# A change to a kernel

A Trainium2 kernel in raw Bass. Each change is traced through the code before it is run; then its result is given, and at the end why.

## The inputs

From the reference program:

~~~python
D_MODEL = 1024
BATCH = 1
SEQ = 1024
DEPTH = 1
DEC_BATCH = 8
DEC_SEQ = 1
PAST_LEN = 512
PAGE_SIZE = 128
D_MIX = D_MODEL
D_GROUP = D_MIX // 4
HEAD_DIM = D_GROUP // 4
H_FOX = D_GROUP // HEAD_DIM
H_NSA = D_GROUP // HEAD_DIM
G_NSA = 2
H_MEM = D_GROUP // HEAD_DIM
D_FOX = H_FOX * HEAD_DIM
D_NSA = H_NSA * HEAD_DIM
D_POOL = D_GROUP
D_MEMX = H_MEM * HEAD_DIM
KV_NSA = G_NSA * HEAD_DIM
POOL_WINDOWS = (2, 4, 8, 16)
N_POOL_GROUPS = len(POOL_WINDOWS)
POOL_GW = D_POOL // N_POOL_GROUPS
POOL_BUF = max(POOL_WINDOWS) - 1
N_MEM = 256
NSA_BLOCK = 64
NSA_TOPN = 16
NSA_WINDOW = 512
NSA_CMP_HID = 256
Q_BLOCK = 128
FGT_BIAS_MEAN = 3.0
RMS_EPS = 1e-6
NEG_INF = -1e30
FORCE_SCORE = 1e4
D_IN = 3 * D_FOX + H_FOX + D_NSA + 6 * KV_NSA + 3 * H_NSA + D_POOL + D_MEMX + D_MIX
kernel_name = "hymba_fox_nsa_pool_decoder_step"
F32 = jnp.float32
_drawn_inputs = setup_inputs
def setup_inputs(seed: int = 0) -> dict:
    key = jax.random.key(seed)
    k = jax.random.split(key, 24)
    n_pages = PAST_LEN // PAGE_SIZE
    n_used = DEC_BATCH * n_pages
    n_phys = n_used + max(1, n_used // 4)
    w_buf = min(NSA_WINDOW, PAST_LEN)
    def nrm(kk, shape, s=1.0):
        return s * jax.random.normal(kk, shape, F32)
    return {
        "x_prompt": nrm(k[0], (BATCH, SEQ, D_MODEL)),
        "x_sample": nrm(k[1], (DEC_BATCH, DEC_SEQ, D_MODEL)),
        "cache_fox_kv": nrm(k[2], (DEPTH, n_phys, PAGE_SIZE, 2, H_FOX, HEAD_DIM)),
        "cache_fox_lf": jax.nn.log_sigmoid(FGT_BIAS_MEAN + nrm(k[3], (DEPTH, n_phys, PAGE_SIZE, H_FOX))),
        "cache_nsa_kv": nrm(k[4], (DEPTH, n_phys, PAGE_SIZE, 4, G_NSA, HEAD_DIM)),
        "state_nsa_win": nrm(k[5], (DEPTH, DEC_BATCH, w_buf, 2, G_NSA, HEAD_DIM)),
        "state_pool": nrm(k[6], (DEPTH, DEC_BATCH, POOL_BUF, D_POOL)),
        "cache_mem_kv": nrm(k[7], (DEPTH, DEC_BATCH, N_MEM, 2, H_MEM, HEAD_DIM)),
        "page_table": jax.random.permutation(k[8], n_phys)[:n_used].reshape(DEC_BATCH, n_pages).astype(jnp.int32),
        "mem_prompt": nrm(k[9], (BATCH, N_MEM, D_MODEL)),
        "norm_g": 1.0 + nrm(k[10], (DEPTH, D_MODEL), 0.05),
        "w_in": nrm(k[11], (DEPTH, D_MODEL, D_IN), D_MODEL ** -0.5),
        "b_fgt": FGT_BIAS_MEAN + nrm(k[12], (DEPTH, H_FOX), 0.5),
        "nsa_pe": nrm(k[13], (DEPTH, 2, NSA_BLOCK, HEAD_DIM), 0.1),
        "nsa_w1": nrm(k[14], (DEPTH, 2, NSA_BLOCK * HEAD_DIM, NSA_CMP_HID), (NSA_BLOCK * HEAD_DIM) ** -0.5),
        "nsa_w2": nrm(k[15], (DEPTH, 2, NSA_CMP_HID, HEAD_DIM), (NSA_CMP_HID / 2.0) ** -0.5),
        "pool_w": nrm(k[16], (DEPTH, N_POOL_GROUPS, POOL_GW, POOL_GW), POOL_GW ** -0.5),
        "pool_scale": 1.0 + nrm(k[17], (DEPTH, D_POOL), 0.1),
        "w_mem_kv": nrm(k[18], (DEPTH, D_MODEL, 2 * D_MEMX), D_MODEL ** -0.5),
        "w_out": nrm(k[19], (DEPTH, D_MIX, D_MODEL), D_MIX ** -0.5),
        "final_g": 1.0 + nrm(k[20], (D_MODEL,), 0.05),
    }
def setup_inputs(seed=0):
    import zlib
    import numpy as np
    out = dict(_drawn_inputs(seed))
    spreads = {}
    factors = {'cache_fox_lf': 4.847, 'nsa_pe': 4.883}
    for name, (base, spread) in spreads.items():
        noise = np.random.default_rng([zlib.crc32(name.encode()), seed]).standard_normal(out[name].shape)
        drawn = base * np.exp(spread * noise) if base else spread * noise
        out[name] = jnp.asarray(drawn.astype(out[name].dtype))
    for name, factor in factors.items():
        out[name] = (out[name] * factor).astype(out[name].dtype)
    return out
~~~

## The kernel

This version passes the check below. Parts that the changes do not touch are left out, as marked.

~~~python
from contextlib import ExitStack
import concourse.bass as bass
from concourse import mybir
F32 = mybir.dt.float32
F32R = mybir.dt.float32r
BF16 = mybir.dt.bfloat16
I32 = mybir.dt.int32
ALU = mybir.AluOpType
ACT = mybir.ActivationFunctionType
AX = mybir.AxisListType
P = 128
D = 1024
KC = D // P
T = 1024
NB = 8
TT = T + NB
NQ = T // P
H = 4
DH = 64
# ... lines 20 to 22 left out
PAST = 512
NPG = PAST // P
NMEM = 256
WIN_T = 512 // P
CH = TT // 3
BLK = 64
NCB = T // BLK
SCB = PAST // BLK
# ... lines 31 to 37 left out
TILES = [("memk", 0, 0), ("memk", 1, 128), ("memv", 0, 256), ("memv", 1, 384),
# ... lines 39 to 46 left out
NT = len(TILES)
AT = {(w, j): m for m, (w, j, _) in enumerate(TILES)}
# ... lines 49 to 54 left out
def attention_units():
# ... lines 56 to 59 left out
    win = [("win", h, i, max(0, i - WIN_T), min(i, WIN_T) + 1) for i in order for h in range(H)]
# ... lines 61 to 63 left out
UNITS = MEM_U + FOX_U + NSA_U
# ... lines 65 to 67 left out
STEPS = [("item", 0), ("item", 1), ("item", 2), ("item", 3), ("project", 0), ("item", 4),
# ... lines 69 to 73 left out
         ("project", 12), ("natural", 11), ("pair", 4), ("natural", 12), ("pair", 5), ("pair", 6), ("pair", 7),
         ("attend", 1),
         ("project", 13), ("project", 14), ("natural", 13), ("compress", 0), ("project", 15), ("pair", 8), ("pair", 9),
         ("pair", 10), ("pair", 11), ("project", 16), ("natural", 15), ("pair", 12), ("pair", 13), ("pair", 14), ("pair", 15),
# ... lines 78 to 88 stand in the diff
    return g // 2
def build(nc, x_p, x_s, c_fox, c_lf, c_nsa, st_win, st_pool, c_mem, ptab, mem_p, norm_g, w_in, b_f, pe_, w1,
          w2, pool_w, pool_s, w_mem, w_out, fin_g,
          y_p, y_s, o_foxkv, o_lf, o_nsakv, o_nsawin, o_pool, o_memkv, o_foxkv_s, o_lf_s, o_nsakv_s, o_win_s,
          o_pool_s):
    with ExitStack() as ctx:
        def sb(name, shape, dt=F32):
            return ctx.enter_context(nc.sbuf_tensor(name, shape, dt))
        def sem(name):
            return ctx.enter_context(nc.semaphore(name))
        ctx.enter_context(nc.allow_non_contiguous_dma(reason="small strided rows"))
        HH = sb("HH", [P, KC * TT], F32R)
        HL = sb("HL", [P, KC * TT], F32R)
        WR = sb("WR", [P, 2, KC, P])
        WH = sb("WH", [P, 2, KC, P], F32R)
        WL = sb("WL", [P, 2, KC, P], F32R)
        AUG = sb("AUG", [P, 8, TT])
        XT = sb("XT", [P, TT])
        NAT = sb("NAT", [P, NQ * 512])
        VW = sb("VW", [P, NQ * P])
        KW = sb("KW", [P, 4 * P])
        PP = sb("PP", [P, 4 * 1024])
        OB = sb("OB", [P, 4096 + NJ * (R_ALL + 1)])
# ... lines 112 to 125 left out
        VS = sb("VS", [P, 8, NB])
        KCa = sb("KCa", [DH + 2, 2, NCB])
        KCs = sb("KCs", [P, NB * SCB])
        VCP = sb("VCP", [96, 2 * P])
        VCs = VCP[0:NB * SCB, 0:P]
# ... lines 131 to 144 left out
        oTs = VS
# ... lines 146 to 148 left out
        hh = HH[:, 0:KC * TT].rearrange("p (k t) -> p k t", k=KC)
        hl = HL[:, 0:KC * TT].rearrange("p (k t) -> p k t", k=KC)
        woh = HH[:, 0:KC * D].rearrange("p (k t) -> p k t", k=KC)
        wol = HL[:, 0:KC * D].rearrange("p (k t) -> p k t", k=KC)
# ... lines 153 to 173 left out
        PS = ctx.enter_context(nc.psum_tensor("PS", [P, 8, 512], F32))
        def bk(i):
            return PS[:, i, :]
# ... lines 177 to 179 left out
        gf = NAT[:, 2048:3072]
# ... lines 181 to 207 left out
        s_hi = sem("s_hi")
        s_lo = sem("s_lo")
        s_w = [sem(f"s_w{i}") for i in range(2)]
# ... lines 211 to 216 stand in the diff
        s_TD = sem("s_TD")
        s_fA = sem("s_fA")
        s_fD = sem("s_fD")
# ... lines 220 to 236 left out
        s_st = sem("s_st")
# ... lines 238 to 248 left out
        s_kv = [sem(f"s_kv{i}") for i in range(4)]
        s_lfp = sem("s_lfp")
        s_sd = sem("s_sd")
        s_sS = sem("s_sS")
        s_vr = sem("s_vr")
        s_oT = sem("s_oT")
        s_g = sem("s_g")
# ... lines 256 to 258 left out
        s_y1 = sem("s_y1")
# ... lines 260 to 262 left out
        s_xf = [sem(f"s_xf{i}") for i in range(2)]
# ... lines 264 to 272 left out
        s_sx = sem("s_sx")
        s_se = sem("s_se")
        s_px = sem("s_px")
        s_gf = sem("s_gf")
        ring = PP[:, :].rearrange("p (s c) -> p s c", s=4)
        KTA = NAT[:, 0:1024].rearrange("p (s c) -> p s c", s=2)
# ... lines 279 to 285 left out
        PTs = NAT[:, 3360:3872].rearrange("p (g r) -> p g r", g=NPG)
        PTn = NAT[0:NB, 3872:4000]
        PTc = NAT[0:NB * SCB, 4000:4032]
        VNEW = VW[0:NB, :]
        KNEW = KW[64:64 + NB, :]
# ... lines 291 to 294 left out
        BIAS = XT[:, 0:PAST + 1]
        OT0 = 4096 + 4096
        X = OB[:, OT0:OT0 + PAST + 1]
        poolp = OB[0:15, OT0 + 520:OT0 + 776]
# ... lines 299 to 304 stand in the diff
        def _(pe):
            mm, tr = nc.tensor.matmul, nc.tensor.transpose
            nA, nD = [0], [0]
# ... lines 308 to 312 left out
            def job_d():
                if nD[0]:
                    pe.wait_ge(s_fD, nD[0])
                nD[0] += 1
                return bk(7)
            def jobs_taken():
                pe.wait_ge(s_fA, nA[0])
                pe.wait_ge(s_fD, nD[0])
# ... lines 321 to 334 left out
            def passes(out, lhs, rhs, k):
                mm(out, lhs[0], rhs[0], start=(k == 0), stop=False)
                mm(out, lhs[0], rhs[1], start=False, stop=False)
                return mm(out, lhs[1], rhs[0], start=False, stop=(k == KC - 1))
            def project(m):
                what = TILES[m][0]
                s = m % 2
                pe.wait_ge(s_split, m + 1)
                if m >= 2:
                    pe.wait_ge(s_eva, m - 1)
# ... lines 345 to 349 left out
                else:
                    for c in range(3):
                        for k in range(KC):
                            t = slice(c * CH, (c + 1) * CH)
# ... lines 354 to 359 stand in the diff
            def natural(m):
                what = TILES[m][0]
                taken(m)
                halves = {"memk": ((0,), (1,)), "memv": ((0,), (1,)), "kw": ((4, 5), (6, 7))}.get(
# ... lines 364 to 532 left out
            def pool_last(j):
# ... lines 534 to 536 left out
            def pool_map(j):
# ... lines 538 to 546 left out
            def sample_new():
# ... lines 548 to 556 left out
            JOBS = [("A", 0, [(pg, 0) for pg in range(4)]), ("D", 0, [(pg, 1) for pg in range(4)]),
# ... lines 558 to 560 left out
            def keys_t(b, jn):
                side, br, blocks = JOBS[jn]
                width = 256 if br in (0, 3) else P
                pe.wait_ge(s_kv[br], (64 if br in (0, 1) else 16) * (b + 1))
                out = job_a() if side == "A" else job_d()
                for n, (pg, a) in enumerate(blocks):
                    last = tr(out[:, n * P:(n + 1) * P], ring[:, br, pg * width + a * P:pg * width + a * P + P],
                              ident[:, :])
                last.then_inc(s_TA if side == "A" else s_TD, 1)
            def key_scores(b, jn):
                side, br, _ = JOBS[jn]
                n = (3 if side == "A" else 2) * b + NTH[jn]
                if side == "A":
                    pe.wait_ge(s_fA, mark["K"][0] + n + 1)
                else:
                    pe.wait_ge(s_fD, mark["K"][1] + n + 1)
                kt = (KTA if side == "A" else KTD)[:, n % 2, :]
                rows = slice(32 * br, 32 * br + 32)
                if br == 0:
                    a = jn
                    last = mm(PS[rows, 0, :], QZF[:, a, b, :], kt, start=(b == 0 and a == 0),
                              stop=(b == NB - 1 and a == 1))
                elif br == 3:
                    for a in range(2):
                        last = mm(PS[rows, 0, 0:256], QZM[:, a, b, :], kt[:, a * 256:(a + 1) * 256],
                                  start=(b == 0 and a == 0), stop=(b == NB - 1 and a == 1))
                else:
                    last = mm(PS[rows, 0, :], QZN[:, b, :], kt, start=(b == 0), stop=(b == NB - 1))
# ... lines 589 to 603 stand in the diff
                           stop=(b == NB - 1 and a == 1))
                for b in range(NB):
                    mm(PS[32:64, 4, 0:1], QZN[:, b, :], KNS[:, b:b + 1], start=(b == 0), stop=(b == NB - 1))
                for b in range(NB):
                    mm(PS[64:96, 4, 0:1], QZN[:, b, :], KNW[:, b:b + 1], start=(b == 0), stop=(b == NB - 1))
                for b in range(NB):
                    last = mm(PS[0:32, 5, 0:SCB], QZN[:, b, :], KCs[:, b * SCB:(b + 1) * SCB], start=(b == 0),
# ... lines 611 to 616 stand in the diff
                    last = tr(out[:, pg * P:(pg + 1) * P], X[:, pg * P:(pg + 1) * P], ident[:, :])
                last.then_inc(s_TA, 1)
                out = job_d()
                tr(out[0:NB, 0:P], XN8[:, :], ident[:, :])
                tr(out[0:NB * SCB, P:P + 32], XC[0:32, 16:16 + NB * SCB], ident[0:32, 0:32]).then_inc(s_TD, 1)
                pe.wait_ge(s_psd, 1)
                out = job_a()
                for j in range(2):
# ... lines 625 to 672 stand in the diff
                    s = t % 2
                    for half in range(2):
                        for k in range(KC):
# ... lines 676 to 732 left out
        def _(act):
            act1 = nc.scalar.activation
            nA, own = [0], [0]
            def link(ins):
                own[0] += 1
                ins.then_inc(s_a, 1)
                act.wait_ge(s_a, own[0])
            def job():
                nA[0] += 1
                act.wait_ge(s_TA, nA[0])
                return bk(6)
            def done(ins):
                ins.then_inc(s_fA, 1)
            def copy(out, in_, scale=None):
                if scale is None:
                    return act1(out, in_, ACT.Copy)
                return act1(out, in_, ACT.Copy, scale=scale)
# ... lines 750 to 759 left out
            def hi(i):
# ... lines 761 to 763 left out
                dst = mth[:, :, i * P:(i + 1) * P] if i < 2 else hh[:, :, (i - 2) * P:(i - 2) * P + rows]
                copy(dst, src).then_inc(s_hi, 1)
            def take(m):
                what, j, _ = TILES[m]
                s = m % 2
                act.wait_ge(s_proj, m + 1)
# ... lines 770 to 772 left out
                if what == "gate":
                    act.wait_ge(s_TD, mark["natural", 3][1])
                    copy(cut(XT[0:16, :]), PS[0:16, 3 * s:3 * s + 3, 0:CH]).then_inc(s_eva, 1)
                elif what == "z":
                    act1(cut(AUG[:, j, :]), PS[:, 3 * s:3 * s + 3, 0:CH], ACT.Silu).then_inc(s_eva, 1)
                elif what == "memk":
                    copy(AUG[0:DH, 4 + 2 * j, 0:NMEM], bk(4 + s)[0:DH, 0:NMEM]).then_inc(s_eva, 1)
                elif what == "memv":
# ... lines 781 to 783 left out
                    copy(XT[0:DH, 0:NMEM], bk(4 + s)[0:DH, 0:NMEM]).then_inc(s_eva, 1)
                elif what in QNI:
                    copy(QNs[:, QNI[what] + 2 * j, :], news, SCALE)
                    copy(cut(AUG[0:DH, 2 * j, :]), src, SCALE).then_inc(s_eva, 1)
                elif what in KNI:
                    slot = {"foxk": 4 + 2 * j, "ks": 4, "kw": 6}[what]
                    copy(KNs[:, KNI[what] + 2 * j, :], news)
                    copy(cut(AUG[0:DH, slot, :]), src).then_inc(s_eva, 1)
                else:
                    copy(VS[0:DH, VSI[what, j], :], news)
                    if what == "pool":
                        copy(cut(PP[0:DH, j * 1056 + 15:j * 1056 + 15 + TT]), src).then_inc(s_eva, 1)
# ... lines 796 to 801 stand in the diff
                nat_free(act, m)
                n = {"memk": 1, "memv": 1, "kw": 2}.get(what, 4)
                dst, c = nat_place(what, j)
                copy(dst[:, 0:n, c:c + P], out[:, 0:n * P].rearrange("p (t c) -> p t c", c=P)).then_inc(s_fA, 1)
            def attend(u0, u1):
                for u in [u0, u0 + 1] + list(range(u0 + 2, u1 + 2)):
# ... lines 808 to 816 left out
                    if u0 <= v < u1:
                        for g in range(G0[v], G0[v + 1]):
                            if g % 2:
# ... lines 820 to 825 left out
                                copy(PP[:, o:o + n * P], bk(5)[:, 0:n * P]).then_inc(s_cA, 1)
            def const(dst, src):
                act.dma_start(dst, src).then_inc(s_cst, 16)
            act.dma_start(gbc, norm_g.partition_broadcast(P)).then_inc(s_gb, 16)
# ... lines 830 to 836 left out
            for step, n in STEPS:
# ... lines 838 to 875 left out
                elif step == "cmp_scores":
                    act.wait_ge(s_cmv, 1)
                    act1(PP[:, 0:512], PP[:, 0:512], ACT.Exp).then_inc(s_cma, 1)
# ... lines 879 to 890 left out
                elif step == "sample_new":
                    out = job()
                    act.wait_ge(s_nst, 80)
                    done(copy(VNEW[:, 0:512], out[0:NB, :]))
                    out = job()
# ... lines 896 to 917 stand in the diff
                        act.wait_ge(s_g, t + 1)
                        if t >= 2:
# ... lines 920 to 922 left out
                        copy(hv, gg).then_inc(s_gh, 1)
                    hi_part(0)
                    for t in range(NQ + 1):
                        if t < NQ:
                            hi_part(t + 1)
# ... lines 928 to 934 stand in the diff
                             scale=1.0 / D).then_inc(s_ys, 1)
                assert (step, n) not in mark or mark[step, n][0] == nA[0], (step, n, mark[step, n], nA)
        @block.vector
        def _(dve):
            v = nc.vector
            nD, own = [0], [0]
            def link(ins):
                own[0] += 1
                ins.then_inc(s_v, 1)
                dve.wait_ge(s_v, own[0])
            def job():
                nD[0] += 1
                dve.wait_ge(s_TD, nD[0])
                return bk(7)
            def done(ins):
                ins.then_inc(s_fD, 1)
# ... lines 951 to 973 left out
            def take(m):
                what, j, _ = TILES[m]
# ... lines 976 to 1007 left out
            def natural(m):
                what, j, _ = TILES[m]
# ... lines 1010 to 1012 left out
                dst, c = nat_place(what, j)
# ... lines 1014 to 1019 left out
            def norm(u):
                what, h, i, _, _ = UNITS[u]
                dve.wait_ge(s_pv, u + 1)
                dst = o_nat[:, {"mem": 1, "fox": 0, "sel": 2, "win": 2}[what], i, h * DH:(h + 1) * DH]
# ... lines 1024 to 1051 left out
            def pool_mean(j):
# ... lines 1053 to 1057 left out
                def add(out, a, lo_, shift, rows=slice(0, P)):
# ... lines 1059 to 1075 left out
            for step, n in STEPS:
# ... lines 1077 to 1216 left out
                elif step == "sample_keys":
                    for b in range(NB):
                        for c in range(2):
                            q = 2 * b + c
                            out = job()
                            if q >= 2:
                                dve.wait_ge(s_sS, 5 * ((q - 2) // 2) + 2 * ((q - 2) % 2) + 2)
# ... lines 1224 to 1234 left out
                elif step == "sample_values":
                    dve.wait_ge(s_sS, 5 * NB + 1)
# ... lines 1237 to 1242 left out
                    v.tensor_reduce(XC[0:32, 4:5], XC[0:32, 8:16], AX.X, ALU.max, negate=True).then_inc(s_sx, 1)
# ... lines 1244 to 1251 left out
                    v.tensor_tensor(XC[0:32, 16:80].rearrange("p (b n) -> p b n", b=NB),
                                    E8[0:32, :].unsqueeze(2).to_broadcast([32, NB, SCB]),
                                    XC[0:32, 8:16].unsqueeze(1).to_broadcast([32, NB, SCB]), ALU.mult).then_inc(s_px, 1)
# ... lines 1255 to 1272 stand in the diff
                        sz = AUG[:, :, t * P:t * P + cols]
# ... lines 1274 to 1284 stand in the diff
                            dve.wait_ge(s_y, t - 1)
                        part = lambda x_: x_[:, (t % 2) * 1024:(t % 2 + 1) * 1024].rearrange(
                            "p (k c) -> p k c", k=KC)[:, :, 0:cols]
                        v.tensor_tensor(part(TL), gg, part(TH).bitcast(F32), ALU.subtract).then_inc(s_gl, 1)
                    def final(t):
                        rows = NB if t == NQ else P
                        dve.wait_ge(s_ys, t + 1)
                        if t == 0:
                            dve.wait_ge(s_gf, 16)
# ... lines 1294 to 1298 left out
                    for t in range(NQ + 1):
# ... lines 1300 to 1305 left out
                        dve.wait_ge(s_y, t + 1)
                        dve.wait_ge(s_xf[s], 16 * (t // 2 + 1))
                        if t >= 2:
# ... lines 1309 to 1315 stand in the diff
        def _(pool):
            g = nc.gpsimd
            own = [0]
            def link(ins):
                own[0] += 1
                ins.then_inc(s_pb, 1)
                pool.wait_ge(s_pb, own[0])
# ... lines 1323 to 1328 left out
            def split(s, landed, hi_, lo_, count):
                pool.wait_ge(s_w[s], landed)
                g.tensor_tensor(hi_, WR[:, s, :, :], ones, ALU.mult).then_inc(s_wcp, 1)
                pool.wait_ge(s_wcp, count)
                g.tensor_tensor(lo_, WR[:, s, :, :], hi_.bitcast(F32), ALU.subtract).then_inc(s_split, 1)
                pool.wait_ge(s_split, count)
            def split_pair(it):
                for s in range(2):
                    used, landed, count = it * 2 + (s - 1), it * 16 + 16, it * 2 + (s + 1)
                    pool.wait_ge(s_proj, used)
# ... lines 1339 to 1384 left out
                   allow_small_or_imprecise_dtypes=True).then_inc(s_pc, 1)
            pool.wait_ge(s_pc, 2)
            with pool.Fori(4, NT // 2) as it:
# ... lines 1388 to 1397 stand in the diff
            win, wout = w_in[0], w_out[0]
            def load_x(i):
                src = mem_p[0, i * P:(i + 1) * P, :] if i < 2 else xs if i == 10 else xp[(i - 2) * P:(i - 1) * P, :]
# ... lines 1401 to 1406 left out
            def load_w(m):
                if m >= 2:
                    sp.wait_ge(s_split, m - 1)
                if m == AT["gate", 0]:
                    for dst, c, sem_ in ((slice(0, H), C_F, s_w[m % 2]), (slice(H, 16), C_G, s_wg)):
# ... lines 1412 to 1422 stand in the diff
            def load_pair(q):
                kind, n, half = q // 16, (q % 16) // 2, q % 2
# ... lines 1425 to 1431 left out
                for a in range(2):
                    pg = page(NPG * n + 2 * half + a)
                    for g in range(2):
                        src = c_nsa[0, bass.ds(pg, 1), :, kind, g, :].rearrange("o (j r) d -> (o j) r d", r=2)
                        dst = pair_slot(q)[a * DH:(a + 1) * DH, g, :].rearrange("p (r d) -> p r d", r=2)
                        sp.dma_start(dst, src).then_inc(s_pair[n], 16)
# ... lines 1438 to 1443 left out
            def store_nat(dst, what):
                sp.dma_start(dst, what).then_inc(s_nst, 16)
            def jobs_done(step, n):
                a, d = mark[step, n]
                sp.wait_ge(s_fA, a)
                sp.wait_ge(s_fD, d)
# ... lines 1450 to 1488 left out
            sp.dma_start(AUG[64:66, :, :], AUG[96:98, :, :]).then_inc(s_aug, 16)
# ... lines 1490 to 1508 left out
            jobs_done("natural", 20)
            ow = o_nsawin[0, 0].rearrange("(t p) a g d -> p t a (g d)", p=P)
# ... lines 1511 to 1557 stand in the diff
                             LFR[pg * NB:(pg + 1) * NB, :].rearrange("b (h t) -> b h t", h=H)).then_inc(s_sd, 16)
# ... lines 1559 to 1575 stand in the diff
                    sp.wait_ge(s_TA, b * 3 + (ka + 1))
                    sp.wait_ge(s_TD, b * 2 + (kd + 1))
                elif br == 2:
# ... lines 1579 to 1611 stand in the diff
                             PP[0:rows, (t % 2) * 1024:(t % 2 + 1) * 1024]).then_inc(s_yst[t % 2], 16)
                if t + 2 <= NQ:
# ... lines 1614 to 1617 left out
            sp.wait_ge(s_st, 16 * 13)
# ... lines 1619 to 1634 left out
    for i, shape in enumerate(_OUTS):
# ... lines 1636 to 1639 left out
~~~

## The check

Each version is built for the chip and then run in the instruction-level simulator with its race detector on. The run must end, and the outputs must be finite and agree with the reference within bounds. A version can fail by a data race, a semaphore race, a deadlock, NaN or inf, wrong values, a read of memory that it has not written, or a refusal by the build. The simulator fills memory that was never written with NaN and refuses most reads of bytes that still belong to an earlier tile. The race detector takes semaphore waits and drains, with what follows from them, as order. Queue order serves between TensorE's matmuls and transposes, except in the row-tile case below; on another engine it does not order a compute instruction's write after an earlier compute instruction's read, whatever the distance. It also counts as data races, when nothing orders them, two engines on one PSUM bank and 32-partition quadrant, reads included; two matmuls from different row tiles of one tiling mode into one bank and quadrant; and two Pool instructions in which different Q7 cores both read or both write the same 16 partitions, the cores being counted from each operand's start partition. A wait on an engine's compute instruction covers its earlier compute instructions. Most reads of SBUF or PSUM bytes last written under another tensor's name are refused, padding included.

## Change 1, to the kernel above

~~~diff
--- before.py
+++ after.py
@@ -78,11 +78,12 @@
          ("compress", 1), ("project", 17), ("cmp_scores", 0), ("project", 18), ("natural", 17), ("project", 19),
          ("natural", 18), ("cmp_turn", 0), ("project", 20), ("natural", 19), ("cmp_out", 0), ("natural", 20),
          ("attend", 2),
-         ("project", 21), ("pool_last", 0), ("project", 22), ("pool_last", 1), ("project", 23), ("project", 24),
-         ("pool_map", 0), ("project", 25), ("project", 26), ("pool_map", 1)] + [
-         ("project", m) for m in range(27, 31)] + [
-         ("sample_new", 0), ("sample_keys", 0), ("sample_values", 0), ("mix", 0)]
+         ("project", 21), ("pool_last", 0), ("project", 22), ("pool_last", 1), ("project", 23),
+         ("pool_map", 0), ("project", 24), ("project", 25), ("pool_map", 1), ("sample_new", 0), ("sample_keys", 0),
+         ("sample_values", 0), ("mix", 0)]
 PHASE = [(0, len(MEM_U)), (len(MEM_U), len(MEM_U) + len(FOX_U)), (len(MEM_U) + len(FOX_U), len(UNITS))]
+ZK = AT["z", 3]
+KEY_JOBS = [[range(10 * i + a, 10 * i + b) for a, b in ((0, 4), (4, 7), (7, 10))] for i in range(4)]
 def even(g):
     return (g + 1) // 2
 def odd(g):
@@ -211,6 +212,11 @@
         s_wcp = sem("s_wcp")
         s_split = sem("s_split")
         s_proj = sem("s_proj")
+        s_zp = sem("s_zp")
+        s_zt = sem("s_zt")
+        s_wo = [sem(f"s_wo{i}") for i in range(4)]
+        s_woh = sem("s_woh")
+        s_wol = sem("s_wol")
         s_eva = sem("s_eva")
         s_evd = sem("s_evd")
         s_TA = sem("s_TA")
@@ -299,6 +305,12 @@
         PSUMS = OB[0:NB, OT0 + 776:OT0 + 1032]
         STP = [PP[0:NB, 3152:3216], PP[0:NB, 3216:3408], PP[0:NB, 3408:3856], NAT[0:NB, 3096:4056]]
         POOLD = NAT[:, 0:2048].rearrange("p (j t) -> p j t", j=2)
+        v_ring = [XT[:, 0:1024], PP[:, 2048:2560], PP[:, 2560:3072], PP[:, 3072:3584]]
+        XW = WR[:, :, :, :].rearrange("p s k c -> p s (k c)")
+        def wo_raw(j):
+            if j % 4 < 2:
+                return WR[:, (NT + j) % 2, :, :]
+            return PP[:, (j % 2) * 1024:(j % 2 + 1) * 1024].rearrange("p (k c) -> p k c", k=KC)
         block = ctx.enter_context(nc.Block())
         mark = {}
         @block.tensor
@@ -354,6 +366,15 @@
                             last = passes(bk(3 * s + c)[:, 0:CH], (WH[:, s, k, :], WL[:, s, k, :]),
                                           (hh[:, k, t], hl[:, k, t]), k)
                 last.then_inc(s_proj, 1)
+            def project_chunk(m, c):
+                s = m % 2
+                if c == 0:
+                    pe.wait_ge(s_split, m + 1)
+                    taken(m - 1)
+                t = slice(c * CH, (c + 1) * CH)
+                for k in range(KC):
+                    last = passes(bk(1 + c)[:, 0:CH], (WH[:, s, k, :], WL[:, s, k, :]), (hh[:, k, t], hl[:, k, t]), k)
+                last.then_inc(s_proj if c == 2 else s_zp, 1)
             def taken(m):
                 pe.wait_ge(s_eva, m + 1)
                 pe.wait_ge(s_evd, DVE_TAKES[m + 1])
@@ -589,15 +610,16 @@
                 last.then_inc(s_sS, 1)
             def sample_keys():
                 jobs_taken()
-                taken(NT - 1)
                 pe.wait_ge(s_qz, 1)
                 mark["K"] = (nA[0], nD[0])
-                for b in range(NB):
-                    for jn in range(5):
-                        keys_t(b, jn)
-                        if jn:
-                            key_scores(b, jn - 1)
-                    key_scores(b, 4)
+                for i in range(4):
+                    for c in range(3):
+                        project_chunk(ZK + i, c)
+                        for n in KEY_JOBS[i][c]:
+                            keys_t(n // 5, n % 5)
+                            if n:
+                                key_scores((n - 1) // 5, (n - 1) % 5)
+                key_scores(NB - 1, 4)
                 for b in range(NB):
                     for a in range(2):
                         mm(PS[0:32, 4, 0:1], QZF[:, a, b, :], KNF[:, a, b:b + 1], start=(b == 0 and a == 0),
@@ -611,6 +633,8 @@
                               stop=(b == NB - 1))
                 last.then_inc(s_sS, 1)
             def sample_values():
+                for c in range(3):
+                    project_chunk(NT - 1, c)
                 pe.wait_ge(s_px, 1)
                 out = job_a()
                 for pg in range(NPG):
@@ -625,48 +649,55 @@
                     last = tr(out[:, j * NB:(j + 1) * NB], PSUMS[:, j * P:(j + 1) * P], ident[0:NB, 0:NB])
                 last.then_inc(s_TA, 1)
                 jobs_taken()
-                mm(bk(0)[:, 0:32], VNEW[:, 0:P], PTn[:, 0:32], start=True, stop=False)
-                mm(bk(3)[:, 0:32], VNEW[:, P:2 * P], PTn[:, 0:32], start=True, stop=False)
-                mm(bk(1)[:, 0:32], VNEW[:, 4 * P:5 * P], PTn[:, 32:64], start=True, stop=False)
-                mm(bk(1)[:, 0:32], VNEW[:, 5 * P:6 * P], PTn[:, 64:96], start=False, stop=False)
-                mm(bk(1)[:, 0:32], VCs[:, :], PTc, start=False, stop=False)
-                for b in range(NB):
-                    for br in range(4):
-                        pe.wait_ge(s_kv[br], (64 if br in (0, 1) else 16) * (NB + b + 1))
-                        npg = 2 if br == 3 else 4
-                        for pg in range(npg):
-                            if br in (0, 3):
-                                for a in range(2):
-                                    c = 4 * b + 2 * a
-                                    dst = bk({(0, 0): 0, (0, 1): 3, (3, 0): 2, (3, 1): 4}[br, a])[:, c:c + 2]
-                                    last = mm(dst, ring[:, br, pg * 256 + a * P:pg * 256 + a * P + P],
-                                              PTs[:, pg, 32 * br + c:32 * br + c + 2], start=(br == 3 and pg == 0),
-                                              stop=(pg == npg - 1 and (br == 3 or b == NB - 1)))
-                            else:
-                                last = mm(bk(1)[:, 4 * b:4 * b + 4], ring[:, br, pg * P:(pg + 1) * P],
-                                          PTs[:, pg, 32 * br + 4 * b:32 * br + 4 * b + 4], start=False,
-                                          stop=(pg == 3 and br == 2 and b == NB - 1))
-                        last.then_inc(s_vr, 1)
                 out = job_d()
                 for j in range(2):
                     for a in range(2):
                         last = mm(out[a * DH:(a + 1) * DH, j * NB:(j + 1) * NB], PLW[a * DH:(a + 1) * DH, j, :],
                                   PLT[a * DH:(a + 1) * DH, j, :], start=True, stop=True)
                 last.then_inc(s_TD, 1)
+            def values(b):
+                c = 4 * b
+                def weigh(dst, new, tiles):
+                    for n, (lhs, rhs) in enumerate(new):
+                        mm(dst, lhs, rhs, start=(n == 0), stop=False)
+                    for n, (br, width, a, npg, p0) in enumerate(tiles):
+                        pe.wait_ge(s_kv[br], (64 if br in (0, 1) else 16) * (NB + b + 1))
+                        for pg in range(npg):
+                            last = mm(dst, v_ring[br][:, pg * width + a * P:pg * width + a * P + P],
+                                      PTs[:, pg, p0:p0 + dst.shape[1]], start=(not new and n == 0 and pg == 0),
+                                      stop=(n == len(tiles) - 1 and pg == npg - 1))
+                        if br in (1, 2) or a == 1:
+                            last.then_inc(s_vr, 1)
+                for a in range(2):
+                    q = c + 2 * a
+                    weigh(bk(6)[:, 32 * a + q:32 * a + q + 2], [(VNEW[:, a * P:(a + 1) * P], PTn[:, q:q + 2])],
+                          [(0, 256, a, NPG, q)])
+                weigh(bk(6)[:, 64 + c:68 + c],
+                      [(VNEW[:, 4 * P:5 * P], PTn[:, 32 + c:36 + c]), (VNEW[:, 5 * P:6 * P], PTn[:, 64 + c:68 + c]),
+                       (VCs[:, :], PTc[:, c:c + 4])],
+                      [(1, P, 0, NPG, 32 + c), (2, P, 0, NPG, 64 + c)])
+                for a in range(2):
+                    q = c + 2 * a
+                    weigh(bk(6)[:, 96 + 32 * a + q:98 + 32 * a + q], [], [(3, 256, a, 2, 96 + q)])
             def turn(t):
-                if t >= 2:
-                    pe.wait_ge(s_g, t - 1)
+                if t:
+                    pe.wait_ge(s_g, t)
                 for c in range(KC):
-                    last = tr(bk(4 + 2 * (t % 2) + c // 4)[:, (c % 4) * P:(c % 4 + 1) * P],
+                    last = tr(bk(4 + c // 4)[:, (c % 4) * P:(c % 4 + 1) * P],
                               o_nat[:, O_SLOT[c // 2], t, (c % 2) * P:(c % 2 + 1) * P], ident[:, :])
                 last.then_inc(s_oT, 1)
             def mix():
                 jobs_taken()
                 turn(0)
-                pe.wait_ge(s_split, NT + KC)
+                for b in range(3):
+                    values(b)
+                taken(NT - 1)
+                pe.wait_ge(s_wol, KC)
                 for t in range(NQ + 1):
                     if t + 1 < NQ:
                         turn(t + 1)
+                    if t + 3 < NB:
+                        values(t + 3)
                     pe.wait_ge(s_gl, t + 1)
                     if t >= 2:
                         pe.wait_ge(s_y1, t - 1)
@@ -796,6 +827,13 @@
                     else:
                         xt_free(act, m)
                         copy(cut(XT[0:DH, :]), src).then_inc(s_eva, 1)
+            def take_chunk(m, c):
+                if c == 2:
+                    act.wait_ge(s_proj, m + 1)
+                else:
+                    act.wait_ge(s_zp, 2 * (m - ZK) + c + 1)
+                act1(AUG[:, TILES[m][1], c * CH:(c + 1) * CH], bk(1 + c)[:, 0:CH],
+                     ACT.Silu).then_inc(s_eva if c == 2 else s_zt, 1)
             def natural(m):
                 what, j, _ = TILES[m]
                 out = job()
@@ -896,22 +934,33 @@
                     done(copy(KNEW, out[0:NB, :]))
                 elif step == "sample_keys":
                     act.wait_ge(s_qz, 1)
-                    for b in range(NB):
+                    q = 0
+                    for i in range(4):
                         for c in range(3):
-                            q = 3 * b + c
-                            out = job()
-                            if q >= 2:
-                                act.wait_ge(s_sS, 5 * ((q - 2) // 3) + 2 * ((q - 2) % 3) + 1)
-                            done(copy(KTA[:, q % 2, :], out))
+                            take_chunk(ZK + i, c)
+                            for n in KEY_JOBS[i][c]:
+                                if n % 5 not in (0, 2, 4):
+                                    continue
+                                out = job()
+                                if q >= 2:
+                                    act.wait_ge(s_sS, 5 * ((q - 2) // 3) + 2 * ((q - 2) % 3) + 1)
+                                done(copy(KTA[:, q % 2, :], out))
+                                q += 1
                 elif step == "sample_values":
+                    take_chunk(NT - 1, 0)
                     act.wait_ge(s_sx, 1)
                     act1(X[:, :], X[:, :], ACT.Exp, bias=XC[:, 0:1], accum_out=XC[:, 1:2])
                     act1(XC[0:32, 8:16], XC[0:32, 8:16], ACT.Exp, bias=XC[0:32, 4:5],
                          accum_out=XC[0:32, 5:6]).then_inc(s_se, 1)
+                    take_chunk(NT - 1, 1)
+                    take_chunk(NT - 1, 2)
                     out = job()
                     done(copy(PTs.rearrange("p g r -> p (g r)"), out))
                     out = job()
                     done(copy(PLT.rearrange("p j b -> p (j b)"), out[:, 0:2 * NB]))
+                    for j in range(KC):
+                        act.wait_ge(s_wo[j % 4], 16 * (j // 4 + 1))
+                        copy(woh[:, :, j * P:(j + 1) * P], wo_raw(j)).then_inc(s_woh, 1)
                 elif step == "mix":
                     def hi_part(t):
                         cols = NB if t == NQ else P
@@ -928,7 +977,7 @@
                         rows = NB if t == NQ else P
                         s = t % 2
                         act.wait_ge(s_y1, t + 1)
-                        act1(PP[0:rows, 2048 + s * 1024:3072 + s * 1024], PP[0:rows, s * 1024:(s + 1) * 1024], ACT.Square,
+                        act1(XW[0:rows, s, :], PP[0:rows, s * 1024:(s + 1) * 1024], ACT.Square,
                              accum_out=rms[0:rows, t:t + 1]).then_inc(s_sq, 1)
                         act.wait_ge(s_sq, NQ + 2 + t)
                         act1(rms[0:rows, 16 + t:17 + t], rms[0:rows, t:t + 1], ACT.Sqrt, bias=epsc[0:rows, :],
@@ -1255,18 +1304,24 @@
                     out = job()
                     v.tensor_copy(PTn, out[0:NB, 0:P])
                     done(v.tensor_copy(PTc, out[0:NB * SCB, P:P + 32]))
-                    dve.wait_ge(s_vr, 4 * NB)
-                    for a in range(2):
-                        for p_ in range(2):
-                            h = 2 * a + p_
-                            r, q = slice(p_ * DH, (p_ + 1) * DH), slice(a * DH, (a + 1) * DH)
-                            v.tensor_copy(oTs[r, a, :], bk(3 * a)[r, h:32:4])
-                            v.tensor_copy(oTs[r, 6 + a, :], bk(2 + 2 * a)[r, h:32:4])
-                            v.tensor_copy(oTs[r, 2 + a, :], bk(1)[q, h:32:4])
                     out = job()
                     done(v.tensor_copy(oTs[:, 4:6, :], out[:, 0:2 * NB].rearrange("p (j b) -> p j b", j=2)))
-                    dve.wait_ge(s_fD, nD[0])
+                    for j in range(KC):
+                        dve.wait_ge(s_woh, j + 1)
+                        c = slice(j * P, (j + 1) * P)
+                        v.tensor_tensor(wol[:, :, c], wo_raw(j), woh[:, :, c].bitcast(F32),
+                                        ALU.subtract).then_inc(s_wol, 1)
                 elif step == "mix":
+                    def sample_outputs():
+                        dve.wait_ge(s_vr, 4 * NB)
+                        for a in range(2):
+                            for p_ in range(2):
+                                h = 2 * a + p_
+                                r, q = slice(p_ * DH, (p_ + 1) * DH), slice(a * DH, (a + 1) * DH)
+                                v.tensor_copy(oTs[r, a, :], bk(6)[r, 32 * a + h:32 * a + 32:4])
+                                v.tensor_copy(oTs[r, 6 + a, :], bk(6)[r, 96 + 32 * a + h:128 + 32 * a:4])
+                                last = v.tensor_copy(oTs[r, 2 + a, :], bk(6)[q, 64 + h:96:4])
+                        link(last)
                     def gate(t):
                         cols = NB if t == NQ else P
                         gg = G2[:, t % 2, :].rearrange("p (k c) -> p k c", k=KC)[:, :, 0:cols]
@@ -1274,11 +1329,11 @@
                         if t >= 2:
                             dve.wait_ge(s_gh, t - 1)
                         if t == NQ:
+                            sample_outputs()
                             v.tensor_tensor(gg, oTs[:, :, :], sz, ALU.mult).then_inc(s_g, 1)
                         else:
                             dve.wait_ge(s_oT, t + 1)
-                            b0 = 4 + 2 * (t % 2)
-                            src = PS[:, b0:b0 + 2, :].rearrange("p a (k c) -> p (a k) c", k=4)
+                            src = PS[:, 4:6, :].rearrange("p a (k c) -> p (a k) c", k=4)
                             v.tensor_tensor(gg, src, sz, ALU.mult).then_inc(s_g, 1)
                         dve.wait_ge(s_gh, t + 1)
                         if t >= 2:
@@ -1309,7 +1364,7 @@
                             dve.wait_ge(s_yst[s], 16 * (t // 2))
                         v.tensor_tensor(PP[0:rows, s * 1024:(s + 1) * 1024],
                                         PS[0:rows, 2 * s:2 * s + 2, :].rearrange("p a c -> p (a c)"),
-                                        PP[0:rows, 2048 + s * 1024:3072 + s * 1024], ALU.add).then_inc(s_y1, 1)
+                                        XW[0:rows, s, :], ALU.add).then_inc(s_y1, 1)
                     final(NQ)
                 assert mark[step, n][1] == nD[0], (step, n, mark[step, n], nD)
         @block.gpsimd
@@ -1388,10 +1443,6 @@
                 split_pair(it)
             pool.wait_ge(s_proj, NT - 2)
             split(0, 16 * (NT // 2 + 1), WH[:, 0, :, :], WL[:, 0, :, :], NT)
-            pool.wait_ge(s_proj, NT)
-            for j in range(KC):
-                c = slice(j * P, (j + 1) * P)
-                split((NT + j) % 2, 16 * ((NT + j) // 2 + 1), woh[:, :, c], wol[:, :, c], NT + j + 1)
         @block.sync
         def _(sp):
             xp, xs = x_p[0], x_s[:, 0, :]
@@ -1412,11 +1463,8 @@
                         sp.dma_start(WR[:, m % 2, :, dst],
                                      win[:, c:c + dst.stop - dst.start].rearrange("(k p) c -> p k c", p=P)).then_inc(sem_, 16)
                     return
-                if m >= NT:
-                    src = wout[:, (m - NT) * P:(m - NT + 1) * P]
-                else:
-                    what, _, c = TILES[m]
-                    src = (w_mem[0] if what in ("memk", "memv") else win)[:, c:c + P]
+                what, _, c = TILES[m]
+                src = (w_mem[0] if what in ("memk", "memv") else win)[:, c:c + P]
                 sp.dma_start(WR[:, m % 2, :, :], src.rearrange("(k p) c -> p k c", p=P)).then_inc(s_w[m % 2], 16)
             def page(i):
                 return sp.value_load(ptb[0:1, bass.ds(i, 1)], min_val=0, max_val=c_fox.shape[1] - 1)
@@ -1511,47 +1559,45 @@
             store_nat(ow[:, :, 0, :], kw)
             store_nat(ow[:, :, 1, :], vw[:, 4:8, :])
             load_w(22)
+            load_w(23)
             sp.wait_ge(s_on, len(UNITS))
             sp.wait_ge(s_nst, 80)
             for g, w in enumerate(POOLW):
                 src = st_pool[0, :, 16 - w:15, g * DH:(g + 1) * DH]
                 sp.dma_start(STP[g].rearrange("p (r c) -> p r c", c=DH), src).then_inc(s_stp, 16)
-            load_w(23)
-            sp.dma_start(o_pool_s[0, :, 0:14, :], st_pool[0, :, 1:15, :]).then_inc(s_st, 16)
-            sp.dma_start(o_win_s[0, :, 0:511], st_win[0, :, 1:512]).then_inc(s_st, 16)
-            for b in range(NB):
+            def load_lf(b):
                 for pg in range(NPG):
                     pn = page(NPG * b + pg)
                     sp.dma_start(LFP[pg * NB + b:pg * NB + b + 1, :],
                                  c_lf[0, bass.ds(pn, 1)].rearrange("o t h -> o (t h)")).then_inc(s_lfp, 16)
-            load_w(24)
-            jobs_done("pool_last", 1)
-            sp.dma_start(o_pool[0, 0], poolp).then_inc(s_st, 16)
-            for m in range(25, NT):
+            for m in range(24, 28):
                 load_w(m)
+                for b in (2 * m - 48, 2 * m - 47):
+                    load_lf(b)
             def pages(b):
                 return [page(b * NPG + pg) for pg in range(NPG)]
-            def load_kv(b, br, kv, pn):
+            def load_kv(b, br, kv, pn, slots):
                 if br in (0, 1):
                     for pg in range(NPG):
                         if br == 0:
-                            dst = ring[:, 0, pg * 256:(pg + 1) * 256]
+                            dst = slots[0][:, pg * 256:(pg + 1) * 256]
                             src = c_fox[0, bass.ds(pn[pg], 1), :, kv, :, :].rearrange("o t h d -> (o t) (h d)")
                         else:
-                            dst = ring[:, 1, pg * P:(pg + 1) * P]
+                            dst = slots[1][:, pg * P:(pg + 1) * P]
                             src = c_nsa[0, bass.ds(pn[pg], 1), :, 2 + kv, :, :].rearrange("o t g d -> (o t) (g d)")
                         sp.dma_start(dst, src).then_inc(s_kv[br], 16)
                 elif br == 2:
                     src = st_win[0, bass.ds(b, 1), :, kv, :, :].rearrange("o (t p) g d -> p (o t) (g d)", p=P)
-                    sp.dma_start(ring[:, 2, 0:512].rearrange("p (t c) -> p t c", t=4), src).then_inc(s_kv[2], 16)
+                    sp.dma_start(slots[2][:, 0:512].rearrange("p (t c) -> p t c", t=4), src).then_inc(s_kv[2], 16)
                 else:
                     src = c_mem[0, bass.ds(b, 1), :, kv, :, :].rearrange("o (t p) h d -> p (o t) (h d)", p=P)
-                    sp.dma_start(ring[:, 3, 0:512].rearrange("p (t c) -> p t c", t=2), src).then_inc(s_kv[3], 16)
+                    sp.dma_start(slots[3][:, 0:512].rearrange("p (t c) -> p t c", t=2), src).then_inc(s_kv[3], 16)
             sp.wait_ge(s_pd, 2)
             sp.wait_ge(s_psum, 1)
+            k_ring = [ring[:, br, :] for br in range(4)]
             first = pages(0)
             for br in range(4):
-                load_kv(0, br, 0, first)
+                load_kv(0, br, 0, first, k_ring)
             sp.wait_ge(s_lfr, 1)
             for pg in range(NPG):
                 sp.dma_start(LFT[:, pg * P:(pg + 1) * P],
@@ -1559,17 +1605,6 @@
             sp.dma_start(LFT[:, PAST:PAST + 1], lf[0:NB, NQ, :]).then_inc(s_sd, 16)
             for dst, c in ((GC[32:64, 0:1], 1), (GC[64:96, 0:1], 2), (GC[0:32, 1:2], 0)):
                 sp.dma_start(dst, fga[0:NB, NQ, H + c:16:3]).then_inc(s_sd, 16)
-            jobs_done("sample_new", 0)
-            sp.dma_start(o_foxkv_s[0, :, 0, 0].rearrange("b h d -> b (h d)"), KNEW[:, 0:256]).then_inc(s_st, 16)
-            sp.dma_start(o_foxkv_s[0, :, 0, 1].rearrange("b h d -> b (h d)"), VNEW[:, 0:256]).then_inc(s_st, 16)
-            sp.dma_start(o_nsakv_s[0, :, 0, 0:2].rearrange("b a g d -> b (a g d)"), VNEW[:, 256:512]).then_inc(s_st, 16)
-            sp.dma_start(o_nsakv_s[0, :, 0, 2].rearrange("b g d -> b (g d)"), KNEW[:, 256:384]).then_inc(s_st, 16)
-            sp.dma_start(o_nsakv_s[0, :, 0, 3].rearrange("b g d -> b (g d)"), VNEW[:, 512:640]).then_inc(s_st, 16)
-            sp.dma_start(o_win_s[0, :, 511, 0].rearrange("b g d -> b (g d)"), KNEW[:, 384:512]).then_inc(s_st, 16)
-            sp.dma_start(o_win_s[0, :, 511, 1].rearrange("b g d -> b (g d)"), VNEW[:, 640:768]).then_inc(s_st, 16)
-            sp.dma_start(o_pool_s[0, :, 14, :], VNEW[:, 768:1024]).then_inc(s_st, 16)
-            for m in (NT, NT + 1):
-                load_w(m)
             ka, kd = mark["K"]
             def slot_read(b, br):
                 if br == 0:
@@ -1579,33 +1614,71 @@
                     sp.wait_ge(s_TD, b * 2 + (kd + 2))
                 else:
                     sp.wait_ge(s_TA, b * 3 + (ka + (2 if br == 1 else 3)))
-            with sp.Fori(1, NB) as b:
+            for m in (28, 29, 30):
+                load_w(m)
+                n = m - 28
+                with sp.Fori(2 * n + 1, 2 * n + 3) as b:
+                    pn = pages(b)
+                    for br in range(4):
+                        slot_read(b - 1, br)
+                        load_kv(b, br, 0, pn, k_ring)
+            pn = pages(NB - 1)
+            for br in range(4):
+                slot_read(NB - 2, br)
+                load_kv(NB - 1, br, 0, pn, k_ring)
+            sp.dma_start(o_pool[0, 0], poolp).then_inc(s_st, 16)
+            sp.dma_start(o_pool_s[0, :, 0:14, :], st_pool[0, :, 1:15, :]).then_inc(s_st, 16)
+            sp.dma_start(o_win_s[0, :, 0:511], st_win[0, :, 1:512]).then_inc(s_st, 16)
+            def load_wo(j):
+                if j < 2:
+                    sp.wait_ge(s_split, NT - 1 + j)
+                elif j < 4:
+                    slot_read(NB - 1, j - 2)
+                else:
+                    sp.wait_ge(s_wol, j - 3)
+                sp.dma_start(wo_raw(j), wout[:, j * P:(j + 1) * P].rearrange("(k p) c -> p k c", p=P)).then_inc(s_wo[j % 4], 16)
+            first = pages(0)
+            load_wo(0)
+            load_wo(2)
+            load_wo(3)
+            for br in (1, 2, 3):
+                if br != 2:
+                    slot_read(NB - 1, max(br, 2))
+                load_kv(0, br, 1, first, v_ring)
+            load_wo(1)
+            sp.wait_ge(s_sx, 1)
+            load_kv(0, 0, 1, first, v_ring)
+            sp.dma_start(gf, fin_g.rearrange("(o d) -> o d", o=1).partition_broadcast(P)).then_inc(s_gf, 16)
+            for j in range(4, KC):
+                load_wo(j)
+            def load_values(b):
                 pn = pages(b)
                 for br in range(4):
-                    slot_read(b - 1, br)
-                    load_kv(b, br, 0, pn)
-            for m in range(NT + 2, NT + KC):
-                load_w(m)
-            first = pages(0)
-            for br in range(4):
-                slot_read(NB - 1, br)
-                load_kv(0, br, 1, first)
-            with sp.Fori(1, NB) as b:
-                pn = pages(b)
-                for br in range(4):
-                    sp.wait_ge(s_vr, b * 4 + (br - 3))
-                    load_kv(b, br, 1, pn)
-            sp.wait_ge(s_vr, 4 * NB)
-            sp.dma_start(gf, fin_g.rearrange("(o d) -> o d", o=1).partition_broadcast(P)).then_inc(s_gf, 16)
+                    sp.wait_ge(s_vr, 4 * (b - 1) + (1, 2, 3, 4)[br])
+                    load_kv(b, br, 1, pn, v_ring)
+            for b in (1, 2):
+                load_values(b)
+            sp.dma_start(o_foxkv_s[0, :, 0, 0].rearrange("b h d -> b (h d)"), KNEW[:, 0:256]).then_inc(s_st, 16)
+            sp.dma_start(o_foxkv_s[0, :, 0, 1].rearrange("b h d -> b (h d)"), VNEW[:, 0:256]).then_inc(s_st, 16)
+            sp.dma_start(o_nsakv_s[0, :, 0, 0:2].rearrange("b a g d -> b (a g d)"), VNEW[:, 256:512]).then_inc(s_st, 16)
+            sp.dma_start(o_nsakv_s[0, :, 0, 2].rearrange("b g d -> b (g d)"), KNEW[:, 256:384]).then_inc(s_st, 16)
+            sp.dma_start(o_nsakv_s[0, :, 0, 3].rearrange("b g d -> b (g d)"), VNEW[:, 512:640]).then_inc(s_st, 16)
+            sp.dma_start(o_win_s[0, :, 511, 0].rearrange("b g d -> b (g d)"), KNEW[:, 384:512]).then_inc(s_st, 16)
+            sp.dma_start(o_win_s[0, :, 511, 1].rearrange("b g d -> b (g d)"), VNEW[:, 640:768]).then_inc(s_st, 16)
+            sp.dma_start(o_pool_s[0, :, 14, :], VNEW[:, 768:1024]).then_inc(s_st, 16)
             def load_x2(t):
                 rows = NB if t == NQ else P
-                if t >= 2:
+                if t < 2:
+                    sp.wait_ge(s_wol, KC)
+                else:
                     sp.wait_ge(s_ys, t - 1)
-                sp.dma_start(PP[0:rows, 2048 + (t % 2) * 1024:3072 + (t % 2) * 1024],
-                             xs if t == NQ else xp[t * P:(t + 1) * P, :]).then_inc(s_xf[t % 2], 16)
+                sp.dma_start(XW[0:rows, t % 2, :], xs if t == NQ else xp[t * P:(t + 1) * P, :]).then_inc(s_xf[t % 2], 16)
             load_x2(0)
             load_x2(1)
+            load_values(3)
             for t in range(NQ + 1):
+                if t + 4 < NB:
+                    load_values(t + 4)
                 rows = NB if t == NQ else P
                 sp.wait_ge(s_yo, t + 1)
                 sp.dma_start(y_s[:, 0, :] if t == NQ else y_p[0, t * P:(t + 1) * P, :],
~~~

### Trace

1. The diff, hunk by hunk.
 - STEPS drops projects 26 to 30. `ZK` and `KEY_JOBS` are added.
 - New semaphores: s_zp, s_zt, s_wo[4], s_woh, s_wol.
 - `v_ring` puts V pages in XT and PP 2048:3584. `XW` views WR, and `wo_raw` uses WR or PP 0:2048.
 - `project_chunk` writes banks 1 to 3. `sample_keys` interleaves it with the key jobs, and `sample_values` takes the last tile.
 - `values(b)` gathers everything in bank 6. `turn` has only banks 4 and 5. `mix` waits for s_wol.
 - ScalarE gets `take_chunk` and the woh copies, and its Square writes XW. VectorE makes wol and moves the sample outputs into `gate(NQ)`. Pool loses the w_out splits.
 - SP reorders its loads and stores.

2. Tile numbers. SP loads 28, 29, 30 last and `split(0, ..., NT)` handles an even last tile, so NT = 31. Projects now stop at 25, so ZK must be 26; z,3 to z,7 are five tiles, 26 to 30. `sample_keys` covers 26..29 and `sample_values` covers 30. s_zp rises by two per tile: tile 26 gives 1, 2; tile 27 gives 3, 4; tile 30 gives 9, 10. The wait `2 * (m - ZK) + c + 1` asks for 1, 2, 3, 4, 9, 10. s_proj still rises once per tile, at c == 2.

3. Banks in the key phase. Can chunk 0 of tile 26 overwrite something unread? Tile 25 had banks 3 to 5 and tile 24 banks 0 to 2; `taken(m - 1)` with m = 26 waits s_eva >= 26, which covers both. Key scores use bank 0, chunks 1 to 3, transposes 6 and 7, new-key scores 4, and the KCs scores 5. Each next tile waits on s_eva of the previous one, incremented on its third chunk, and that covers chunks 0 and 1. Nothing needs to wait on s_zt. Starts in banks 1 to 3 clear no bits of bank 0, since the zero region is one bank.

4. Does the key phase hang? KEY_JOBS[0] is 0..3, 4..6, 7..9. ScalarE takes n%5 in 0, 2, 4, so q counts 0..23 as before. At n = 9, q = 5, its wait is 5*(3//3)+0+1 = 6, the score of job 5; PE issued scores through 8 before it leaves that chunk. Chunk (27,0) waits s_eva >= 27, which ScalarE gives before jobs 7 to 9. The last `key_scores(NB - 1, 4)` brings s_sS to 40. No cycle.

5. SP against it. Tiles 26 and 27 are loaded before K(0). load_w(28) wants s_split 27, whose split wants s_proj 25. Then b = 1, 2 wait for reads of b = 0, 1, all in i = 0. load_w(29) wants split 28 (s_proj 26); b = 3, 4 wait for reads of 2 and 3, in i = 1. load_w(30), b = 5, 6, then b = 7. i = 3 needs tile 29 and b = 6, 7. Each is issued in time.

6. The lf loads moved among load_w(24..27). b pairs are (0,1) to (6,7), all eight. load_w(27) wants split 26, thus s_proj 24, which is project 23. The waiter on s_lfp is in a part left out; only one placed before project 23 and blocking it could close a cycle.

7. w_out. wo_raw(0) is WR slot 31%2 = 1, last held by tile 29: `s_split >= NT - 1 + j` = 30 covers it. wo_raw(1) is slot 0, tile 30, with 31. j = 2, 3 are ring slots 0 and 1, guarded by `slot_read(NB - 1, j - 2)`. j = 4 waits s_wol 1; VectorE had waited s_woh 1, so both readers are done. woh overwrites HH: ScalarE has passed `take_chunk(NT - 1, 2)`, s_proj >= 31, so every matmul on hh and hl has finished. The s_wo counts are 16 and then 32, the second load being issued after the first was consumed.

8. V pages. Branch 1 lands in PP 2048:2560, which is K slot 2, so the wait must be branch 2's: `max(br, 2)` gives it. Branch 2 shares that wait in SP's order. Branch 3 waits its own read. Branch 0 goes to XT, where BIAS was: s_sx sits on a VectorE instruction after the scores were formed. Other aliases of XT are left out.

9. s_vr. In `values(0)` increments fall on fox a = 1 (1), branch 1 (2), branch 2 (3), mem a = 1 (4). `load_values(1)` waits 1, 2, 3, 4; for b = 7 it waits 25..28. PE's s_kv wait for V(b) precedes each increment, so two rounds of one branch never share a count in flight.

10. Accumulation in bank 6. Each `start` clears the bits of the whole bank, so could a group lose its sum? `weigh` runs each group start to stop before the next one, and the Trainium skill's PSUM page says only bits are cleared, not data. Columns: fox 32a+4b+2a, nsa 64+4b, mem 96+32a+4b+2a. The readers take `32 * a + h` step 4 with h = 2a+p_, `64 + h:96:4`, and `96 + 32 * a + h:128 + 32 * a:4`: the same columns, ending below 160. PTn columns c..c+3 hold sample b's weights, as the former full-width product used them. Lhs and rhs start at partition 0 in all of them, so no two row tiles meet.

11. Bank 6 before and after. `jobs_taken()` opens mix, so the PLT copy is done. VectorE reads it after s_vr 32, and PE issues nothing there after values(7) at t = 4.

12. The mix loop. `turn(1)` waits s_g 1, gate(0). gate(t+1) in VectorE's trip t needs turn(t+1), issued before y(t). SP trip 0 loads V(4) after values(3), which PE does at t = 0; trip 3 loads V(7) after values(6) at t = 3. Does the store of y0 hold a load PE needs for y0? V(3) is loaded before the loop, so values(3) does not depend on it. values(4) at PE t = 1 needs V(4), requested before `s_yo >= 1`. values(5) needs SP past s_yo 1, that is final(0), which needs y(0) and, through gate(2) before it, turn(2), which PE issues at t = 1. At the middle trip, values(6) needs s_yo 2, which needs y(1). No cycle; gate(8) comes after values(7).

13. XW. `load_x2(0)` waits s_wol 8, so WR is free. VectorE reads XW before s_y1, ScalarE squares into it after s_y1, and load_x2(2) waits s_ys 1. The y write to PP 0:2048 follows s_y, which PE gave after s_wol 8, so VectorE's write after its own read of wo_raw(6) or (7) is ordered by a semaphore.

14. VectorE on oTs. The removed `dve.wait_ge(s_fD, nD[0])` ordered the write of oTs[:, 4:6]; `link(last)` now waits on a later VectorE instruction and covers it. gate reads AUG of tile 30 after s_woh 8, later than ScalarE's Silu.

15. Removed SP waits. poolp is stored after `slot_read`, whose s_TA follows PE's `jobs_taken`; that gives jobs_done("pool_last"). KNEW and VNEW are stored after s_vr waits, beyond sample_new's jobs. The s_st total of these stores is unchanged.

16. gf now loads after s_sx into NAT 2048:3072 instead of after s_vr 32. KTA lies in 0:1024 and PTs from 3360. KTD and XC are placed in lines left out; KTD's last reads are before s_sS 41 and so before s_sx. A small operand such as E8 or PLT in that range would be hit, but no printed line says so.

17. Weighing. No printed line gives a race, a cycle or a wrong column. The riskiest new access is V branch 1 landing on K slot 2, closed by `slot_read(NB - 1, max(br, 2))`. What remains are aliases of XT and NAT in unseen lines and pool_map's banks after the reordering. The forecast is a pass.

Verdict before the run: it passes the check (chance of passing: 80 in 100).

### Result

The version passed the check.

## Why change 1 passed

A near version failed with a data race:

~~~text
RaceCondition: Single-core race (core 0)
WRITE(PP) without proper synchronization with prior op READ(PP) which is PE instruction #3928, but this WRITE is only synchronized with PE instructions through #3926. The current op is SDMA packets on HWDGE queue of SP (qSPDynamicHW) engines 0,1,2,3,4,5,6,7,8,9,10,11,12,13,14,15 (#320 on engine 0).
Prior Instruction I-5185 :  PE Matmult wait:S[s_fD]>=54 out=[dt.float32@PS_set+3584:[[4096, 128], [1, 128]]] in=[dt.float32@ident_set:[[128, 128], [1, 128]], dt.float32@PP_set+2048:[[4096, 128], [1, 128]]] start_tensor_calc=True stop_tensor_calc=True is_transpose=True tile_size=(128, 128) tile_position=(0, 0) 
[cut]
~~~

From that version to this one:

~~~diff
--- before.py
+++ after.py
@@ -1643,6 +1643,6 @@
             load_wo(3)
             for br in (1, 2, 3):
-                if br > 1:
-                    slot_read(NB - 1, br)
+                if br != 2:
+                    slot_read(NB - 1, max(br, 2))
                 load_kv(0, br, 1, first, v_ring)
             load_wo(1)
~~~

The easiest break is the first V load. Branch 1's V pages go to `PP[:, 2048:2560]`, but `ring` gives branch 2's K pages the same columns (slot 2 starts at 2048). So the load must wait for branch 2's last K transpose, not branch 1's. `slot_read(NB - 1, max(br, 2))` with br = 1 does this: it waits `s_TD` at `b * 2 + (kd + 2)`, b = 7.

In the near version, `if br > 1:` gave branch 1 no wait. SP's latest K wait was then load_wo(3)'s `slot_read(NB - 1, 1)`, on `s_TA`, which covers PE only through branch 1's last K transpose; branch 2's last K transposes come after it. The message agrees. The write is an SP DMA into PP, and the unordered read is a PE transpose whose input is the 128 columns from `PP_set+2048`, where branch 2's K slot starts. Its wait on s_fD marks a D job, which is branch 2's side. PE #3928 is the read, and the write is ordered only through #3926.

Branch 2's V goes to 2560:3072, which K never used, so its columns need no K wait of their own, and it shares branch 1's wait in SP's order. Branch 3 still waits for its own slot.

The deciding rule is the message's: a DMA write must be ordered after the earlier read. The placement comes from the code. The DMA skill page says that waits happen on the issuing sequencer before dispatch.

On a chip. No chip run of this version is shown, and a pass in the simulator leaves that open.

The trace in hindsight. Step 8 decided it: it named the overlap of V branch 1 with K slot 2 and closed it with `max(br, 2)`, and the near version's race confirms that pair. The pass settles, for the checker, the doubts left open in steps 6, 8, 16 and 17: the waiter on s_lfp, the aliases of XT, small operands under gf, and pool_map's banks. Step 6, the XT part of step 8, the trip order of VectorE in step 12, and step 16 rested on left-out lines. The trace named no second fault.

To carry over. When a load moves into a buffer with a new layout, find by column range which old slot it overlaps, and wait for the last reader of that slot rather than of the slot with the same branch number.
